# Retention rotation traffic moved to the sync queue, single-buffered head gate, two alternating v staging slots

A Trainium2 kernel in raw Bass, reviewed for correctness before it was run.

## The reference

~~~python
import jax, jax.numpy as jnp
from jax import lax
import numpy as np
D_MODEL = 1024
BATCH = 1
SEQ = 1024
DEPTH = 1
MLA_HEADS = 8
MLA_Q_RANK = 384
MLA_KV_RANK = 256
MLA_NOPE = 128
MLA_ROPE = 64
MLA_V = 128
MLA_WIDTH = MLA_HEADS * MLA_V
RET_HEADS = 4
RET_QK = 256
RET_V = 512
RET_WIDTH = RET_HEADS * RET_V
RET_CHUNK = 128
ATTN_BLOCK = 128
ROPE_THETA = 10000.0
EPS = 1e-6
IN_SIZES = (MLA_Q_RANK, MLA_KV_RANK, MLA_ROPE, MLA_WIDTH,
            RET_HEADS * RET_QK, RET_HEADS * RET_QK, RET_WIDTH, RET_WIDTH,
            D_MODEL, D_MODEL)
IN_TOTAL = 384 + 256 + 64 + 1024 + 1024 + 1024 + 2048 + 2048 + 1024 + 1024
kernel_name = "hybrid_mla_retention_gated_block"
def _split_points():
    pts, acc = [], 0
    for s in IN_SIZES[:-1]:
        acc += s
        pts.append(acc)
    return pts
def rmsnorm(x, g):
    xf = x.astype(jnp.float32)
    r = xf * lax.rsqrt(jnp.mean(xf * xf, axis=-1, keepdims=True) + EPS)
    return (r * g.astype(jnp.float32)).astype(x.dtype)
def rotary(x, positions):
    d = x.shape[-1]
    inv_freq = ROPE_THETA ** (-jnp.arange(0, d, 2, dtype=jnp.float32) / d)
    ang = positions.astype(jnp.float32)[..., None] * inv_freq
    cos = jnp.cos(ang)[:, :, None, :]
    sin = jnp.sin(ang)[:, :, None, :]
    xf = x.astype(jnp.float32)
    x1, x2 = xf[..., : d // 2], xf[..., d // 2:]
    out = jnp.concatenate([x1 * cos - x2 * sin, x2 * cos + x1 * sin], axis=-1)
    return out.astype(x.dtype)
def causal_block_attention(q, k, v):
    B, S, H, Dh = q.shape
    nb = S // ATTN_BLOCK
    scale = Dh ** -0.5
    qb = q.reshape(B, nb, ATTN_BLOCK, H, Dh).transpose(1, 0, 3, 2, 4)
    k_idx = jnp.arange(S)
    def one_block(args):
        qi, i = args
        s = jnp.einsum('bhqd,bkhd->bhqk', qi, k, preferred_element_type=jnp.float32) * scale
        q_idx = i * ATTN_BLOCK + jnp.arange(ATTN_BLOCK)
        mask = k_idx[None, :] <= q_idx[:, None]
        s = jnp.where(mask[None, None], s, -1e30)
        p = jax.nn.softmax(s, axis=-1).astype(v.dtype)
        return jnp.einsum('bhqk,bkhd->bqhd', p, v)
    out = lax.map(one_block, (qb, jnp.arange(nb)))
    return out.transpose(1, 0, 2, 3, 4).reshape(B, S, H, v.shape[-1])
def mla_branch(c_q, c_kv, k_pe, positions, g_q, w_q_up, g_kv, w_kv_up):
    B, S, _ = c_q.shape
    q = (rmsnorm(c_q, g_q) @ w_q_up).reshape(B, S, MLA_HEADS, MLA_NOPE + MLA_ROPE)
    q = jnp.concatenate([q[..., :MLA_NOPE], rotary(q[..., MLA_NOPE:], positions)], axis=-1)
    kv = (rmsnorm(c_kv, g_kv) @ w_kv_up).reshape(B, S, MLA_HEADS, MLA_NOPE + MLA_V)
    k_nope, v = kv[..., :MLA_NOPE], kv[..., MLA_NOPE:]
    k_rope = rotary(k_pe[:, :, None, :], positions)
    k = jnp.concatenate([k_nope, jnp.broadcast_to(k_rope, (B, S, MLA_HEADS, MLA_ROPE))], axis=-1)
    return causal_block_attention(q, k, v).reshape(B, S, MLA_WIDTH)
def retention_branch(q, k, v, positions, g_ret):
    B, S, _ = q.shape
    H, C = RET_HEADS, RET_CHUNK
    n = S // C
    q = rotary(q.reshape(B, S, H, RET_QK), positions)
    k = rotary(k.reshape(B, S, H, RET_QK), positions) * (RET_QK ** -0.5)
    v = v.reshape(B, S, H, RET_V)
    log_gamma = jnp.log1p(-jnp.exp2(-5.0 - jnp.arange(H, dtype=jnp.float32)))
    idx = jnp.arange(C, dtype=jnp.float32)
    diff = idx[:, None] - idx[None, :]
    decay_in = jnp.where(diff >= 0, jnp.exp(log_gamma[:, None, None] * jnp.maximum(diff, 0.0)), 0.0)
    xi = jnp.exp(log_gamma[:, None] * (idx + 1.0))
    zeta = jnp.exp(log_gamma[:, None] * (C - 1.0 - idx))
    gamma_c = jnp.exp(log_gamma * C)
    def to_chunks(t):
        return t.reshape(B, n, C, H, t.shape[-1]).transpose(1, 0, 3, 2, 4).astype(jnp.float32)
    def step(R, chunk):
        qc, kc, vc = chunk
        inner = jnp.einsum('bhqk,bhkd->bhqd', jnp.einsum('bhqd,bhkd->bhqk', qc, kc) * decay_in[None], vc)
        cross = jnp.einsum('bhqd,bhde->bhqe', qc, R) * xi[None, :, :, None]
        R = R * gamma_c[None, :, None, None] + jnp.einsum('bhkd,bhke->bhde', kc * zeta[None, :, :, None], vc)
        return R, inner + cross
    R0 = jnp.zeros((B, H, RET_QK, RET_V), jnp.float32)
    _, out = lax.scan(step, R0, (to_chunks(q), to_chunks(k), to_chunks(v)))
    out = out.transpose(1, 0, 3, 2, 4).reshape(B, S, H, RET_V)
    mu = jnp.mean(out, axis=-1, keepdims=True)
    var = jnp.mean(jnp.square(out - mu), axis=-1, keepdims=True)
    out = ((out - mu) * lax.rsqrt(var + EPS)).reshape(B, S, RET_WIDTH) * g_ret.astype(jnp.float32)
    return out.astype(q.dtype)
def setup_inputs(seed: int = 0) -> dict:
    key = jax.random.key(seed)
    ks = jax.random.split(key, 17)
    f32 = jnp.float32
    def w(k, shape, fan_in):
        return jax.random.normal(k, shape, f32) * (fan_in ** -0.5)
    def gain(k, shape):
        return 1.0 + 0.02 * jax.random.normal(k, shape, f32)
    x = jax.random.normal(ks[0], (BATCH, SEQ, D_MODEL), f32)
    c = jax.random.normal(ks[1], (BATCH, D_MODEL), f32)
    positions = (jnp.arange(SEQ, dtype=jnp.int32)[None, :]
                 + jax.random.randint(ks[2], (BATCH, 1), 0, 1024, dtype=jnp.int32))
    return {
        "x": x,
        "c": c,
        "positions": positions,
        "w_ada": w(ks[3], (DEPTH, D_MODEL, 3 * D_MODEL), D_MODEL),
        "b_ada": 0.02 * jax.random.normal(ks[4], (DEPTH, 3 * D_MODEL), f32),
        "g_pre": gain(ks[5], (DEPTH, D_MODEL)),
        "w_in": w(ks[6], (DEPTH, D_MODEL, IN_TOTAL), D_MODEL),
        "g_q": gain(ks[7], (DEPTH, MLA_Q_RANK)),
        "w_q_up": w(ks[8], (DEPTH, MLA_Q_RANK, MLA_HEADS * (MLA_NOPE + MLA_ROPE)), MLA_Q_RANK),
        "g_kv": gain(ks[9], (DEPTH, MLA_KV_RANK)),
        "w_kv_up": w(ks[10], (DEPTH, MLA_KV_RANK, MLA_HEADS * (MLA_NOPE + MLA_V)), MLA_KV_RANK),
        "g_ret": gain(ks[11], (DEPTH, RET_WIDTH)),
        "w_proj_mla": w(ks[12], (DEPTH, MLA_WIDTH, D_MODEL), MLA_WIDTH),
        "w_proj_ret": w(ks[13], (DEPTH, RET_WIDTH, D_MODEL), RET_WIDTH),
        "w_out": w(ks[14], (DEPTH, D_MODEL, D_MODEL), D_MODEL),
        "g_final": gain(ks[15], (D_MODEL,)),
    }
def reference(x, c, positions, w_ada, b_ada, g_pre, w_in, g_q, w_q_up, g_kv, w_kv_up,
              g_ret, w_proj_mla, w_proj_ret, w_out, g_final):
    pts = _split_points()
    for l in range(DEPTH):
        mod = jax.nn.silu(c) @ w_ada[l] + b_ada[l]
        shift, scale, gate = jnp.split(mod[:, None, :], 3, axis=-1)
        h = rmsnorm(x, g_pre[l]) * (1.0 + scale) + shift
        proj = h @ w_in[l]
        (c_q, c_kv, k_pe, gate_mla, q_ret, k_ret, v_ret, gate_ret,
         merge_mla, merge_ret) = jnp.split(proj, pts, axis=-1)
        y_mla = mla_branch(c_q, c_kv, k_pe, positions, g_q[l], w_q_up[l], g_kv[l], w_kv_up[l])
        y_mla = y_mla * jax.nn.silu(gate_mla)
        y_ret = retention_branch(q_ret, k_ret, v_ret, positions, g_ret[l]) * jax.nn.silu(gate_ret)
        merged = (jax.nn.sigmoid(merge_mla) * (y_mla @ w_proj_mla[l])
                  + jax.nn.sigmoid(merge_ret) * (y_ret @ w_proj_ret[l]))
        x = x + gate * (merged @ w_out[l])
    return rmsnorm(x, g_final)
_drawn_inputs = setup_inputs
def setup_inputs(seed=0):
    import zlib
    import numpy as np
    out = dict(_drawn_inputs(seed))
    spreads = {}
    factors = {'b_ada': 2.751, 'g_pre': 4.631, 'g_q': 8.0, 'g_kv': 8.0, 'g_ret': 8.0, 'g_final': 2.849}
    for name, (base, spread) in spreads.items():
        noise = np.random.default_rng([zlib.crc32(name.encode()), seed]).standard_normal(out[name].shape)
        drawn = base * np.exp(spread * noise) if base else spread * noise
        out[name] = __import__('jax').numpy.asarray(drawn.astype(out[name].dtype))
    for name, factor in factors.items():
        out[name] = (out[name] * factor).astype(out[name].dtype)
    return out
~~~

## The kernel before

This version passed the check below.

Parts that the change does not touch are left out, as marked.

~~~python
from contextlib import ExitStack
import numpy as np
import concourse.bass as bass
from concourse import mybir
F32 = mybir.dt.float32
F32R = mybir.dt.float32r
I32 = mybir.dt.int32
ALU = mybir.AluOpType
ACT = mybir.ActivationFunctionType
AX = mybir.AxisListType
P = 128
S = 1024
D = 1024
KD = D // P
NT = S // P
HALF = 512
EPS = 1e-6
Q_RANK, KV_RANK, ROPE = 384, 256, 64
KQ, KKV = Q_RANK // P, KV_RANK // P
H_MLA, NOPE, V_MLA = 8, 128, 128
SCALE = float(NOPE + ROPE) ** -0.5
H_RET, RET_QK, RET_V = 4, 256, 512
ACT_TILES = 40
MASKED = -2.0 ** 100
# ... lines 25 to 27 left out
ROUNDER = 12582912.0
PI_BELOW = 3.1415925
COL_C, COL_BADA, COL_GPRE, COL_GQ, COL_GKV, COL_GRET = 0, 8, 24, 32, 35, 37
N_COLS = 53
CC_FREQ_RET, CC_FREQ_MLA, CC_SIGN, CC_HALF_PI, CC_EPS = 0, 1, 2, 3, 4
BASE = 16512
KB = 1024
# ... lines 35 to 42 left out
PERSISTENT = 31 * KB // 4
RING_AT, H_HI_AT, H_LO_AT, Z = PERSISTENT, PERSISTENT + 36 * KB, PERSISTENT + 68 * KB, PERSISTENT + 100 * KB
LAT_TILES = KQ + KKV + 1
K_PE = KQ + KKV
RING, FIRST = 3, 3
GATES = 16
RAW, RAW_FIRST = 6, 3
SEQ = [("l", K_PE)] + [("l", n) for n in range(K_PE)]
R_UP = len(SEQ)
# ... lines 52 to 57 left out
R_V = len(SEQ)
V_GROUPS, V_PARTS = H_RET, KD // 2
SEQ += [("r", n) for n in range(V_GROUPS * V_PARTS)]
FILL_UNITS = V_GROUPS * NT
R_MERGE = len(SEQ)
MERGE_LOAD = (1, 4, 5, 7)
MERGE_SPLIT = (2, 5, 7, 10)
# ... lines 65 to 67 left out
R_RET = len(SEQ)
QUADS = KD // 2
RET_PRODUCTS = 7
A11, A12, A21, A22 = range(4)
RAW_BLOCK = (A11, A21, A11, A12, A12, A11, A22)
SECOND_BLOCK = {1: A22, 5: A21}
SUMMED = (1, 2, 3, 5)
KEPT_SUM = (1, 2, 3)
RET_UNITS = RET_PRODUCTS * QUADS
SUM_BANKS, OTHER_BANKS = (6, 7, 5, 3), (1, 2, 4, 0)
ON_OTHER = (1, 3, 4)
GATED = (3, 4, 5, 6)
T_PLACES = 4
T_GROUPS = 4
EARLY_TILES = 4
YR_FROM, SECOND_FROM = 16, 64
OPERAND_FROM, T_FROM, W_SUMS_FROM, COPIED_FROM = (384, 384, 256, 256, 64, 64, 64, 64), 5, 100, 8
C_FULL_FROM, RET_T_FROM = KD, (16 * KD, 16 * KD, 64, 64)
PAIR_CHUNKS = NT // 2
SUMS_FROM, OUT_HI_FROM = 6, 11
GROUPS_SPLIT = ((0, 1), (2,), (3,), ())
GATE_ROW_AT, GATE_ROW_UNIT = 4, 24
OUT_SPLIT = {15: (0,), 23: (1,), 25: (2, 3), 26: (4, 5), 27: (6, 7)}
OUT_ORDER = (1, 3, 5, 7, 0, 2, 4, 6)
SEQ += [("s", u) for u in range(RET_UNITS)]
R_END = len(SEQ)
R_LAST_V = SEQ.index(("v", 3))
OUT_BANKS = [(1, 2), (4, 0), (6, 7), (5, 3)]
T_LOAD = {29: (0, 1), 30: (2,)}
T_SPLIT = {30: (0, 1), 31: (2,)}
FILL_BANKS = (2, 1, 3)
GATE_PAIRS = ACT_TILES // 2
PAIRS = GATE_PAIRS + (4 * H_RET - RAW) // 2
FORMS, FORM_SLOTS = 7, 5
FORM_AT = (24, 16, 28, 20, 32)
SUMS = 4
LAST = FORMS * (PAIRS - 1)
FIRST_FORMS = 3
FIRST_ROUNDED = [("sum", 0), ("form", 0), ("sum", 1), ("sum", 2), ("sum", 3), ("form", 1), ("form", 2)]
FIRST_LOWERED = [("sum", 0), ("form", 0), ("sum", 1), ("sum", 2), ("form", 1), ("form", 2), ("sum", 3)]
STEPS = H_MLA * NT
X_EARLY, X_BANKS = 5, [0, 1, 2, 3, 4, 5, 7]
WEIGHED_ASIDE = (3, 0, 1, 1)
CHUNKS = [1, 1, 1, 1, 2, 2, 2, 2]
BEFORE = [sum(CHUNKS[:i]) for i in range(NT + 1)]
FILL_START = 42
FILL_STEP = [12, 12, 11, 11, 10, 9, 9, 7]
FILL_END = [12, 10, 8]
FILL_LATE = [12, 12, 12, 12]
UNIT = 3 * KD
CHUNK_STEPS = H_RET * NT
class Layer:
    def __init__(self, nc, sem, a, t, d, out, pools):
# ... lines 121 to 133 left out
        self.v_part_lo = [at("w_lo_aside", RING_AT + 8 * KB, [P, D], F32R)] + [self.w_lo[:, (R_V + n) % RING, :] for n in range(RING)]
        def z(name, kb, shape, dt=F32):
            return at(name, int(Z + kb * KB), shape, dt)
        self.ada = z("ada", 0, [P, 4, 2, KD, 256])
# ... lines 138 to 166 left out
        self.latent_root = z("latent_root", 88, [P, 2, S])
        self.rot = z("rot", 16, [P, 4, S])
        self.split_stage = z("split_stage", 76, [P, 3, 2, S], F32R)
        self.v_up_stage = [z("v_up_stage_%d" % n, kb, [P, 2 * HALF], F32R) for n, kb in enumerate((8, 12, 32))]
        self.k_rope = z("k_rope", 8, [P, 2, S], F32R)
        self.q_rope = [z("q_rope_even", 52, [P, S], F32R), z("q_rope_odd", 48, [P, S], F32R)]
        self.q = [z("q_even", 56, [P, 2, S], F32R), z("q_odd", 16, [P, 2, S], F32R)]
        self.k = [z("k_even", 64, [P, 2, S], F32R), z("k_odd", 24, [P, 2, S], F32R)]
        self.prob = z("prob", 88, [P, 2, S])
        self.head_gate = z("head_gate", 40, [P, 2, S])
        self.v = z("v_head", 0, [P, NT, 2, V_MLA], F32R)
        self.pt_hi, self.pt_lo = z("pt_hi", 72, [P, NT, 256], F32R), z("pt_lo", 80, [P, NT, 256], F32R)
        self.y_full = z("y_full", 96, [P, 2, 256])
        self.qk_raw = [z("qk_raw_%d" % n, kb, [P, 4, P]) for n, kb in enumerate((56, 59, 4))]
        self.qk = z("qk_chunk", 62, [P, 2, 8, P], F32R)
        self.rot_raw, self.rot_table = z("rotation_raw", 32, [P, 4, P]), z("rotation_table", 34, [P, 2, P])
        self.by_sine = z("qk_by_sine", 98, [P, 4, P])
        self.v_chunk = [z("v_chunk_%d" % n, kb, [P, 2, RET_V], F32R) for n, kb in enumerate((52, 40, 48))]
        self.gate_chunk = z("gate_chunk", 16, [P, 3, 4, P])
        self.r_hi, self.r_lo = z("state_hi", 24, [P, 2, RET_V], F32R), z("state_lo", 28, [P, 2, RET_V], F32R)
        self.k_tok = z("k_tok", 22, [P, 2, RET_QK], F32R)
        self.i_lo = z("inner_lo", 71, [P, P], F32R)
        self.i_hi = z("inner_hi", 71.5, [P, P], F32R)
        self.y_ret = [z("y_ret_stage_%d" % n, kb, [P, 4, P]) for n, kb in enumerate((36, 38, 32, 34))]
        self.out_n = z("out_n", 44, [P, 2, RET_V])
        self.merge_t = z("merge_t", 72, [P, 2, HALF])
        late_t = z("merge_t_late", 64, [P, 2, HALF])
# ... lines 194 to 257 left out
        self.p = pools.enter_context(nc.psum_tensor("p_banks", [P, 8, HALF], F32))
# ... lines 259 to 498 left out
    def split_weight(self, act, r):
# ... lines 500 to 511 left out
        elif R_UP <= r < R_UP + RING:
            act.wait_ge(self.form_lo, SUMS + FORMS * PAIRS)
            act.wait_ge(self.form_summed, LAST + (3, 5, 7)[r - R_UP])
        elif r >= RING:
# ... lines 516 to 579 left out
        return 2 * g + (g + 3) // 4
    def filled_by(self, step):
        return self.fill_plan[min(step, len(self.fill_plan) - 1)] if step >= 0 else 0
    def units_filled(self, step):
        return sum(self.fill_unit_end(unit) <= self.filled_by(step) for unit in range(FILL_UNITS))
    def parts_used(self, step):
        return sum(2 * UNIT * (4 * g + 3) + 12 * (part + 1) <= self.filled_by(step)
                   for g in range(V_GROUPS - 1) for part in range(V_PARTS))
    def v_slot(self, unit):
        return 2 if unit in (1, FILL_UNITS - 1) else 0
    def v_place(self, unit):
        return self.v_stage[3 if unit == 1 else self.v_slot(unit)]
    def v_stores(self, unit):
        return sum(self.v_slot(n) == self.v_slot(unit) for n in range(unit))
    def ada_steps(self, q):
        return sum(KD - aside for aside in WEIGHED_ASIDE[:q])
    def form_bank(self, pair, n):
        return (5 * pair + n + 3) % 8
    def lowered(self, f):
# ... lines 599 to 637 left out
    def sync(self, sp):
# ... lines 639 to 656 left out
        for n in range(4):
            sp.dma_start(d["mla_tables"][:, :, n, :], self.mla_made[32 * n:32 * n + 32, :, :]).then_inc(self.tables_stored, 16)
        sp.wait_ge(self.tables_stored, 64)
        for n in range(4):
            sp.dma_start(self.mla_tables[32 * n:32 * n + 32, :, :], d["mla_tables"].rearrange("f c t n -> f c (t n)"))\
# ... lines 662 to 673 left out
        sp.wait_ge(self.sines, 4)
        sp.dma_start(d["ret_tables"].rearrange("a p n -> p a n"), self.ret_made[:, :, :]).then_inc(self.tables_stored, 16)
        sp.wait_ge(self.roped, 6)
        sp.dma_start(d["k_rope"], self.k_rope_made[:, :, :].bitcast(F32)).then_inc(self.k_rope_stored, 16)
# ... lines 678 to 680 left out
        for pair in range(PAIRS):
# ... lines 682 to 687 left out
            for n, out in enumerate((1, 0, 2, 3)):
                tile, half = ((0, 0), (1, 1), (1, 0), (0, 1))[out]
                sp.wait_ge(self.evicted, self.latent_evicted + 5 * pair + 2 + n)
                if pair < GATE_PAIRS:
                    sp.dma_start(d["act_t"][2 * pair + tile][:, half * HALF:(half + 1) * HALF], self.out_stage[out])\
                        .then_inc(self.stored[out], 16)
                else:
                    dst = self.raw_tokens(2 * (pair - GATE_PAIRS) + tile)[:, half * NT // 2:(half + 1) * NT // 2, :]
                    sp.dma_start(dst, self.out_stage[out].rearrange("p (m n) -> p m n", n=P)).then_inc(self.stored[out], 16)
        for r in range(R_UP, R_V):
            kind, i = SEQ[r]
            if r == R_LAST_V + 1:
                for n in range(3):
                    sp.wait_ge(self.split_stored[n], self.store_count[n])
                    sp.wait_ge(self.v_up_stored[n], 16 * 4)
                sp.wait_ge(self.tables_stored, 64 + 16)
                sp.wait_ge(self.k_rope_stored, 16)
                sp.dma_start(self.k_rope[:, :, :].bitcast(F32), d["k_rope"]).then_inc(self.tables_loaded, 16)
# ... lines 706 to 712 left out
            elif kind == "x":
                sp.wait_ge(self.evicted, self.raws + i + 1)
                sp.dma_start(self.raw_tokens(4 * H_RET - RAW + i), self.raw_stage[i % 3].rearrange("p (m n) -> p m n", n=P))\
                    .then_inc(self.raw_stored, 16)
            elif kind == "v":
                for pair in range(4):
# ... lines 719 to 722 left out
                                 src.bitcast(F32).rearrange("p (t n) -> p t n", t=2))\
                        .then_inc(self.split_stored_sem(s), 16)
        for n in range(3):
            sp.wait_ge(self.split_stored[n], self.store_count[n])
        sp.wait_ge(self.w_lo_ready, R_V + V_PARTS)
        for slot in range(4):
            sp.wait_ge(self.stored[slot], 16 * PAIRS)
        self.load_head_gate(sp, 0)
        self.load_qk(sp, 1)
        self.load_head_gate(sp, 1)
        self.load_weight(sp, R_V + V_PARTS)
        sp.wait_ge(*self.done[SEQ.index(("q", H_MLA - 1))])
        self.load_weight(sp, R_V + V_PARTS + 1)
        self.sync_attention(sp)
        self.sync_retention(sp)
        self.sync_output(sp)
    def load_pair(self, sp, pair):
        sp.dma_start(self.w_pair[:, pair % 2, :, :], self.a["w_pairs"][pair]).then_inc(self.pair_loaded[pair % 2], 16)
    def store_split(self, sp, s, dst):
# ... lines 742 to 757 left out
            sp.dma_start(self.q_rope[s][32 * q:32 * q + 32, :].bitcast(F32),
                         d["qr_hl"][h // 4, q % 2][row:row + 32, q // 2, :]).then_inc(self.qk_loaded[s], 16)
    def load_v(self, sp, h):
        if h:
            sp.wait_ge(self.pv_done, 4 * h)
        sp.dma_start(self.v[:, :, :, :].rearrange("p t l n -> p t (l n)").bitcast(F32),
                     self.d["v_hl"][h // 2][:, :, h % 2 * 2 * V_MLA:(h % 2 + 1) * 2 * V_MLA])\
            .then_inc(self.v_loaded, 16)
    def load_head_gate(self, sp, h):
        if h >= 2:
            sp.wait_ge(self.y_done, 4 * (h - 1))
        sp.dma_start(self.head_gate[:, h % 2, :], self.d["act_t"][h]).then_inc(self.head_gate_loaded[h % 2], 16)
    def sync_attention(self, sp):
        d = self.d
        parts = 0
        for g in range(STEPS + 4):
            h, i = divmod(g, NT)
            if i == 4 and 1 <= h < H_MLA - 1:
                self.load_qk(sp, h + 1)
            if i == 5 and 1 <= h < H_MLA - 1:
                self.load_head_gate(sp, h + 1)
            while parts < self.parts_used(g - 1):
                if parts + 2 < (V_GROUPS - 1) * V_PARTS:
                    self.load_weight(sp, R_V + V_PARTS + parts + 2)
                parts += 1
            if g >= 4 and g % 2 == 0:
                pair = (g - 4) // 2
                head, q = divmod(pair, NT // 2)
                sp.wait_ge(self.y_done, pair + 1)
                sp.dma_start(d["y_mla"][head][:, 256 * q:256 * q + 256], self.y_full[:, pair % 2, :])\
                    .then_inc(self.y_stored[pair % 2], 16)
            if g == STEPS - 6:
                sp.wait_ge(self.score_done, STEPS - NT)
                for slot in range(4):
                    sp.wait_ge(self.stored[slot], 16 * PAIRS)
                sp.wait_ge(self.raw_stored, 16 * RAW)
                for n in range(2):
                    self.load_qk_chunk(sp, n)
                self.load_v_chunk(sp, 0)
            if g == STEPS - 1:
                sp.wait_ge(self.y_done, 4 * (H_MLA - 1))
                self.load_v_chunk(sp, 1)
            if g == STEPS + 1:
                sp.wait_ge(self.score_done, STEPS)
                self.load_v_chunk(sp, 2)
                for n in range(3):
                    self.load_gate_chunk(sp, n)
                self.load_set0(sp, 0)
            if g == STEPS + 2:
                self.load_qk_chunk(sp, 2)
                self.load_qk_chunk(sp, 3)
                self.load_set0(sp, 1)
    def load_qk_chunk(self, sp, n):
        if n >= 3:
            sp.wait_ge(self.k_turned, n - 2)
            sp.wait_ge(self.qk_lo_ready, n - 2)
        h, m = divmod(n, NT)
        sp.wait_ge(self.rot_stored, 16 * (n + 1))
        sp.dma_start(self.qk_raw[n % 3][:, :, :].rearrange("p c n -> p (c n)"), self.d["qk"][h, m])\
            .then_inc(self.chunk_loaded[n % 3], 16)
    def load_v_chunk(self, sp, n):
        if n >= 3:
            if (n - 3) % NT < NT - 1:
# ... lines 821 to 823 left out
        if n % NT == 0:
            last = NT * (n // NT + 1) - 1
            if n == 0:
                sp.wait_ge(self.v_stored[2], 16)
            for unit in (last - 2, last - 1, last):
                sp.wait_ge(self.v_stored[self.v_slot(unit)], 16 * (self.v_stores(unit) + 1))
        sp.dma_start(self.v_chunk[n % 3][:, :, :].bitcast(F32), self.d["v_ret"][n // NT, n % NT])\
            .then_inc(self.vc_loaded[n % 3], 16)
# ... lines 832 to 916 left out
    def load_set0(self, sp, k):
        if k == 0:
            sp.wait_ge(self.score_done, STEPS)
        elif k == 1:
            sp.wait_ge(self.turned, BEFORE[NT] * H_MLA)
        else:
            sp.wait_ge(*self.part_free(V_GROUPS - 1, k // 2))
# ... lines 924 to 1000 left out
    def gpsimd(self, pool):
# ... lines 1002 to 1019 left out
            nc.gpsimd.tensor_tensor(a12, a12, a11, ALU.subtract).then_inc(self.form_sums, 1)
        for r in range(R_UP, R_V):
            kind, i = SEQ[r]
            if kind == "b":
                pair = self.rot_pair[r]
                pool.wait_ge(self.rot_made, 4 * pair + 3)
                nc.gpsimd.tensor_tensor(rot[:, 0, :], rot[:, 0, :], rot[:, 2, :], ALU.subtract).then_inc(self.rot_added, 1)
                pool.wait_ge(self.rot_made, 4 * pair + 4)
                nc.gpsimd.tensor_tensor(rot[:, 3, :], rot[:, 3, :], rot[:, 1, :], ALU.add).then_inc(self.rot_added, 1)
        pool.wait_ge(self.v_up_stored[2], 16 * 4)
        pool.wait_ge(self.tables_stored, 64 + 16)
        for slot in range(4):
            pool.wait_ge(self.stored[slot], 16 * PAIRS)
        pool.wait_ge(self.raw_stored, 16 * RAW)
        self.load_rotation(pool, 0)
        units = 0
        for g in range(STEPS + 4):
            while units < self.units_filled(g - 1):
                self.store_fill(pool, units)
                units += 1
            if g % 2 and g // 2 < CHUNK_STEPS:
                self.rotate_chunk(pool, g // 2)
        for k in range(1, CHUNK_STEPS, 2):
            self.token_sums(pool, k)
            if k == 3:
                for unit in range(units, FILL_UNITS):
                    self.store_fill(pool, unit)
        self.gpsimd_output(pool)
    def token_sums(self, pool, k):
        nc = self.nc
        before = SUMS_FROM + 4 * (k // 2)
# ... lines 1051 to 1073 left out
                if product == 1:
                    ins = nc.gpsimd.tensor_tensor(kept, raw, second, ALU.add)
                elif product == 5:
                    ins = nc.gpsimd.tensor_tensor(raw, raw, second, ALU.subtract)
                else:
                    pool.wait_ge(self.w_lo_ready, R_RET + QUADS * (product - 1) + quad + 1)
                    first, other = (kept, raw) if product == 2 else (raw, kept)
                    ins = nc.gpsimd.tensor_tensor(kept, first, other, ALU.subtract)
                ins.then_inc(self.w_sums, 1)
    def load_rotation(self, pool, n):
        h, m = divmod(n, NT)
        pool.dma_start(self.rot_raw[:, :, :].rearrange("p c n -> p (c n)"), self.d["qk"][h, m]).then_inc(self.rot_loaded, 16)
        pool.dma_start(self.rot_table[:, :, :], self.d["ret_tables"].rearrange("a p n -> p a n")[:, :, m * P:(m + 1) * P])\
            .then_inc(self.rot_loaded, 16)
    def rotate_chunk(self, pool, n):
        h, m = divmod(n, NT)
        raw, by_sine = self.rot_raw, self.by_sine
        cos, sin = (self.rot_table[:, c:c + 1, :].broadcast_to([P, 4, P]) for c in range(2))
        pool.wait_ge(self.rot_loaded, 32 * (n + 1))
        if n == 0:
            pool.wait_ge(self.v_stored[2], 16)
        else:
            pool.wait_ge(self.rot_stored, 16 * n)
        self.nc.gpsimd.tensor_tensor(by_sine[:, :, :], raw[:, :, :], sin, ALU.mult).then_inc(self.qk_step, 1)
        self.nc.gpsimd.tensor_tensor(raw[:, :, :], raw[:, :, :], cos, ALU.mult).then_inc(self.qk_step, 1)
        pool.wait_ge(self.qk_step, 4 * n + 2)
        self.nc.gpsimd.tensor_tensor(by_sine[:, 2:4, :], raw[:, 0:2, :], by_sine[:, 2:4, :], ALU.subtract).then_inc(self.qk_step, 1)
        self.nc.gpsimd.tensor_tensor(by_sine[:, 0:2, :], raw[:, 2:4, :], by_sine[:, 0:2, :], ALU.add).then_inc(self.qk_step, 1)
        pool.wait_ge(self.qk_step, 4 * n + 4)
        pool.dma_start(self.d["qk"][h, m], by_sine[:, :, :].rearrange("p c n -> p (c n)")).then_inc(self.rot_stored, 16)
        if n + 1 < CHUNK_STEPS:
            self.load_rotation(pool, n + 1)
    def store_fill(self, queue, unit):
        queue.wait_ge(self.v_lo_ready, unit + 1)
        queue.dma_start(self.d["v_ret"][unit // NT, unit % NT], self.v_place(unit)[:, :, :].bitcast(F32))\
            .then_inc(self.v_stored[self.v_slot(unit)], 16)
    def scalar(self, act):
        nc, a, t = self.nc, self.a, self.t
        consts, cols = t["consts"], t["cols"]
        act.dma_start(consts[:, :], a["consts"]).then_inc(self.cols_loaded, 16)
        quarters = a["positions"].rearrange("(t n) -> t n", t=4)
# ... lines 1115 to 1167 left out
        for r in range(R_UP):
# ... lines 1169 to 1177 left out
            if r == 3:
                act.wait_ge(self.tables_stored, 64 + 16)
                for kind, n in FIRST_ROUNDED[:SUMS + 1]:
                    if kind == "form":
# ... lines 1182 to 1207 left out
        for r in range(R_UP, R_V):
# ... lines 1209 to 1223 left out
            elif kind == "x":
                act.wait_ge(*self.done[r])
                if i >= RAW_FIRST:
                    act.wait_ge(self.raw_stored, 16 * RAW_FIRST)
                    act.wait_ge(self.split_lo_ready, self.splits[SEQ.index(("b", 1))] + 2)
                elif not i:
                    for slot in range(2):
                        act.wait_ge(self.stored[slot], 16 * PAIRS)
                nc.scalar.activation(self.raw_stage[i % 3][:, :], self.two_banks(r), ACT.Copy).then_inc(self.evicted, 1)
            if kind not in "qk":
# ... lines 1234 to 1279 left out
    def activate_pair(self, act, f):
# ... lines 1281 to 1291 left out
        if n == 4:
            source = self.p[:, self.form_bank(pair, 0), :]
            act.wait_ge(self.form_summed, f + 1)
            if pair:
                act.wait_ge(self.stored[0], 16 * pair)
        else:
            act.wait_ge(self.pair_done, SUMS + 5 * pair + (0, 3, 4, 5)[out])
        if H_MLA <= 2 * pair < H_MLA + GATES:
            tile = 2 * pair - H_MLA + (0, 1, 1, 0)[out]
            self.nc.scalar.activation(self.out_stage[out], source, ACT.Silu).then_inc(self.gate_scaled, 1)
            act.wait_ge(self.gate_scaled, 4 * (pair - H_MLA // 2) + (1, 0, 2, 3).index(out) + 1)
            col = COL_GRET + tile
            ins = self.nc.scalar.activation(self.out_stage[out], self.out_stage[out], ACT.Copy,
# ... lines 1305 to 1312 left out
    def sines_of(self, act, b):
# ... lines 1314 to 1317 left out
        if not b:
            act.wait_ge(self.tables_stored, 64)
        made = (self.ret_made, self.mla_made)[b]
        nc.scalar.activation(made[:, 1, :], ang, ACT.Sin).then_inc(self.sines, 1)
# ... lines 1322 to 1324 left out
    def split_hi(self, act, s, src, heads=False):
        if s < 3:
            for out in (2, 3):
                act.wait_ge(self.stored[out], 16 * PAIRS)
            if s:
                act.wait_ge(self.lat_step, (13, 16)[s - 1])
        elif s in self.v_splits:
            i, pair = self.v_splits[s]
            if i:
                act.wait_ge(self.v_up_stored[pair], 16 * i)
        else:
            act.wait_ge(self.split_stored[self.slot_of[s]], self.stores_before[s])
# ... lines 1337 to 1374 left out
            if g == STEPS - 1:
                self.high_qk(act, 0)
            if g == STEPS + 1:
                self.high_chunk(act, 0)
                self.high_qk(act, 1)
    def evict_fill(self, act, unit):
        act.wait_ge(self.fill_summed, unit + 1)
        if unit == 0:
            act.wait_ge(self.raw_stored, 16 * RAW)
        elif unit == 1:
            for slot in range(3):
                act.wait_ge(self.split_stored[slot], self.store_count[slot])
        if self.v_stores(unit):
            act.wait_ge(self.v_stored[self.v_slot(unit)], 16 * self.v_stores(unit))
        self.nc.scalar.activation(self.v_place(unit)[:, 0, :], self.p[:, FILL_BANKS[unit % 3], :], ACT.Copy,
                                  scale=self.t["ret_cols"][:, unit:unit + 1]).then_inc(self.v_hi_ready, 1)
    def high_qk(self, act, n):
        act.wait_ge(self.chunk_loaded[n % 3], 16 * (n // 3 + 1))
        if n >= 2:
            act.wait_ge(self.out_done, n - 1)
        self.nc.scalar.activation(self.qk[:, n % 2, 0:4, :], self.qk_raw[n % 3][:, 0:4, :], ACT.Copy).then_inc(self.qk_hi_ready, 1)
    def low_qk(self, dve, n):
        dve.wait_ge(self.qk_hi_ready, n + 1)
        self.nc.vector.tensor_tensor(self.qk[:, n % 2, 4:8, :], self.qk_raw[n % 3][:, 0:4, :],
                                     self.qk[:, n % 2, 0:4, :].bitcast(F32), ALU.subtract).then_inc(self.qk_lo_ready, 1)
    def high_chunk(self, act, n):
        act.wait_ge(self.k_turned, n + 1)
# ... lines 1402 to 1408 left out
    def scalar_retention(self, act):
        nc, p, t = self.nc, self.p, self.t
        units = 0
        for n in range(CHUNK_STEPS):
# ... lines 1413 to 1415 left out
            act.wait_ge(self.stats_done, 5 * n + 2)
            nc.scalar.activation(self.ret_root[:, cell], self.mean_var[:, s, 1:2], ACT.Sqrt,
                                 scale=t["ret_cols"][:, CHUNK_STEPS + n:CHUNK_STEPS + n + 1],
                                 bias=t["consts"][:, CC_EPS:CC_EPS + 1]).then_inc(self.rooted, 1)
            if m < NT - 1:
                act.wait_ge(self.state_done, self.states_before(n) + 1)
                for half in range(2):
                    nc.scalar.activation(self.r_hi[:, half, :], p[:, 6 + half, :], ACT.Copy).then_inc(self.r_hi_ready, 1)
            act.wait_ge(self.stats_done, 5 * n + 5)
            if n >= 2:
                act.wait_ge(self.out_turned, n - 1)
            nc.scalar.activation(self.out_n[:, s, :], p[:, 4, :], ACT.Identity, scale=self.ret_rstd[:, cell],
                                 bias=self.ret_shift[:, cell]).then_inc(self.ret_normed, 1)
            if n + 1 < CHUNK_STEPS:
                self.high_chunk(act, n + 1)
            if n + 2 < CHUNK_STEPS:
                self.high_qk(act, n + 2)
            if n == len(FILL_LATE) - 1:
                for unit in range(FILL_UNITS - 2, FILL_UNITS):
# ... lines 1435 to 1553 left out
    def rot_products(self, dve, r):
# ... lines 1555 to 1557 left out
        if first and not i:
            dve.wait_ge(self.raw_stored, 16 * RAW_FIRST)
        elif first:
            dve.wait_ge(self.split_lo_ready, self.splits[SEQ.index(("b", i - 1))] + 2)
        tables = (self.cos_mla, self.sin_mla)
        for part in range(2):
            self.nc.vector.tensor_tensor(self.rot[:, part + (0 if first else 2), :], self.two_banks(r),
                                         tables[part if first else 1 - part], ALU.mult).then_inc(self.rot_made, 1)
    def vector(self, dve):
        nc, t, latent = self.nc, self.t, self.latent
# ... lines 1568 to 1729 left out
    def pair_outputs(self, dve, f):
# ... lines 1731 to 1738 left out
        if n == 2:
            dve.wait_ge(self.evicted, self.latent_evicted + 5 * pair + 1)
            if pair:
                dve.wait_ge(self.stored[3], 16 * pair)
            nc.vector.tensor_tensor(fourth, bank, self.first_product[:, :], ALU.add).then_inc(self.pair_done, 1)
        elif n == 3:
            dve.wait_ge(self.pair_done, done + 1)
            if pair:
                dve.wait_ge(self.stored[2], 16 * pair)
            nc.vector.tensor_tensor(third, bank, fourth, ALU.add).then_inc(self.pair_done, 1)
            dve.wait_ge(self.pair_done, done + 2)
            if pair:
                dve.wait_ge(self.stored[1], 16 * pair)
            nc.vector.tensor_tensor(second, self.p[:, self.form_bank(pair, 1), :], third, ALU.add)\
                .then_inc(self.pair_done, 1)
# ... lines 1754 to 1757 left out
    def lower_fill(self, dve, unit):
        dve.wait_ge(self.v_hi_ready, unit + 1)
        stage = self.v_place(unit)
        self.nc.vector.scalar_tensor_tensor(out=stage[:, 1, :], in0=self.p[:, FILL_BANKS[unit % 3], :],
                                            scalar=self.t["ret_cols"][:, unit:unit + 1], in1=stage[:, 0, :].bitcast(F32),
                                            op0=ALU.mult, op1=ALU.subtract).then_inc(self.v_lo_ready, 1)
    def vector_attention(self, dve):
        nc, p = self.nc, self.p
        units = parts = 0
        for g in range(STEPS + 4):
# ... lines 1768 to 1784 left out
            if g >= 4 and g % 2 == 0:
                pair = (g - 4) // 2
                h, q = divmod(pair, NT // 2)
                dve.wait_ge(self.pv_done, pair + 1)
                if q == 0:
                    dve.wait_ge(self.head_gate_loaded[h % 2], 16 * (h // 2 + 1))
                if pair >= 2:
                    dve.wait_ge(self.y_stored[pair % 2], 16 * (pair // 2))
                elif pair == 0:
                    dve.wait_ge(self.v_stored[2], 16)
                nc.vector.tensor_tensor(self.y_full[:, pair % 2, :], p[:, 0, 0:256],
                                        self.head_gate[:, h % 2, 256 * q:256 * q + 256], ALU.mult).then_inc(self.y_done, 1)
            if self.filled_ahead(g) and units < self.units_filled(g - 1):
                self.lower_fill(dve, units)
                units += 1
            if g < STEPS:
                dve.wait_ge(self.exp_done, g + 1)
                nc.vector.reciprocal(self.recip[:, cell], self.row_sum[:, cell]).then_inc(self.recip_done, 1)
                dve.wait_ge(self.recip_done, g + 1)
                nc.vector.tensor_scalar(self.prob[:, g % 2, 0:width], self.prob[:, g % 2, 0:width],
                                        self.recip[:, cell], None, ALU.mult).then_inc(self.prob_done, 1)
            while units < self.units_filled(g - 1):
                self.lower_fill(dve, units)
# ... lines 1808 to 1825 left out
    def merge_unit(self, dve, unit):
# ... lines 1827 to 1832 left out
        nc.vector.scalar_tensor_tensor(out=out, in0=gate, scalar=1.0, in1=self.p[:, self.merge_bank(unit), :],
                                       op0=ALU.add, op1=ALU.mult).then_inc(self.merge_added, 1)
    def merge_bank(self, unit):
        return 1 + unit % 2
# ... lines 1837 to 1860 left out
    def low_chunk(self, dve, n):
# ... lines 1862 to 1865 left out
        first, second = (p[:, self.inner_bank(n), part * P:part * P + P] for part in range(2))
        nc.vector.tensor_tensor(self.inner[:, :], first, self.t["causal_kq"][:, :], ALU.mult).then_inc(self.masked, 1)
        nc.vector.tensor_tensor(second, second, self.t["causal_kq"][:, :], ALU.mult).then_inc(self.masked, 1)
        dve.wait_ge(self.masked, 3 * n + 2)
        nc.vector.tensor_tensor(first, second, self.inner[:, :], ALU.add).then_inc(self.masked, 1)
# ... lines 1871 to 1876 left out
    def vector_retention(self, dve):
        nc, p, t = self.nc, self.p, self.t
        units = 0
        for n in range(CHUNK_STEPS):
# ... lines 1881 to 1897 left out
            nc.vector.tensor_scalar(self.ret_rstd[:, cell], self.ret_rstd[:, cell], 1.0, t["ret_cols"][:, col:col + 1],
                                    ALU.mult, ALU.mult).then_inc(self.stats_done, 1)
            dve.wait_ge(self.stats_done, 5 * n + 4)
            nc.vector.tensor_scalar(self.ret_shift[:, cell], self.mean_var[:, s, 0:1], -1.0, self.ret_rstd[:, cell],
                                    ALU.mult, ALU.mult).then_inc(self.stats_done, 1)
            if m < NT - 1:
                for half in range(2):
                    dve.wait_ge(self.r_hi_ready, 2 * self.states_before(n) + half + 1)
                    nc.vector.tensor_tensor(self.r_lo[:, half, :], p[:, 6 + half, :], self.r_hi[:, half, :].bitcast(F32),
                                            ALU.subtract).then_inc(self.r_lo_ready, 1)
            if n + 1 < CHUNK_STEPS:
                self.low_chunk(dve, n + 1)
            dve.wait_ge(self.out_turned, n + 1)
            dve.wait_ge(self.gc_loaded[n % 3], 16 * (n // 3 + 1))
            if n in (2, 3):
                dve.wait_ge(self.qk_step, 4 * CHUNK_STEPS)
            elif n >= 4:
                dve.wait_ge(*(self.store_done(self.sums_12_stored, n - 4) if n % 2 else self.store_done(self.sums_34_stored, n - 3)))
            nc.vector.tensor_tensor(self.y_ret[n % 4][:, :, :], p[:, 0, :].rearrange("p (a n) -> p a n", n=P),
                                    self.gate_chunk[:, n % 3, :, :], ALU.mult).then_inc(self.yr_done, 1)
            if n + 2 < CHUNK_STEPS:
                self.low_qk(dve, n + 2)
            if n == len(FILL_LATE) - 1:
                for unit in range(FILL_UNITS - 2, FILL_UNITS):
                    self.lower_fill(dve, unit)
# ... lines 1923 to 1940 left out
    def weigh_gate(self, dve, k):
# ... lines 1942 to 1948 left out
        nc.vector.scalar_tensor_tensor(out=self.gate[:, :], in0=self.gate_w[:, k % 2, :], scalar=self.silu_c[:, k:k + 1],
                                       in1=self.gate[:, :], op0=ALU.mult, op1=ALU.add).then_inc(self.gate_step, 1)
    def vector_output(self, dve):
        nc, p = self.nc, self.p
# ... lines 1953 to 1980 left out
        for n in range(NT):
            s = n % 2
            for half in range(2):
# ... lines 1984 to 1989 left out
                nc.vector.tensor_tensor(self.final[:, s, cut], p[:, self.out_bank(n, half), :], self.gate[:, cut],
                                        ALU.mult).then_inc(self.out_step, 1)
                dve.wait_ge(self.out_step, 4 * n + 2 * half + 1 + (n == NT - 1 and half))
                dve.wait_ge(self.res_loaded[s], 16 * (n // 2 + 1))
# ... lines 1994 to 2005 left out
            for half in range(n == NT - 1, 2):
                cut = slice(half * HALF, (half + 1) * HALF)
                nc.vector.scalar_tensor_tensor(out=self.res[:, s, cut], in0=self.final[:, s, cut],
                                               scalar=self.rstd[:, s:s + 1], in1=self.g_final[:, cut],
                                               op0=ALU.mult, op1=ALU.mult).then_inc(self.out_finished, 1)
    def tensor(self, pe):
        nc, t, p = self.nc, self.t, self.p
# ... lines 2013 to 2476 left out
def build(nc, a, out):
    with ExitStack() as ctx:
        def sem(name):
            return ctx.enter_context(nc.semaphore(name))
        def scratch(name, shape, dt=F32):
            return nc.dram_tensor(name, shape, dt, kind="Internal").ap()
# ... lines 2483 to 2542 left out
def kernel(**inputs):
# ... lines 2544 to 2590 left out
    for name, value in arrays.items():
        value = arrays[name] = np.ascontiguousarray(value)
        aps[name] = nc.dram_tensor("in_" + name, value.shape, mybir.dt.from_np(value.dtype), kind="ExternalInput").ap()
# ... lines 2594 to 2596 left out
    out = nc.dram_tensor("out", (S, D), F32, kind="ExternalOutput").ap()
# ... lines 2598 to 2601 left out
~~~

## The change

The change moves the DMAs that fetch and store each rotated q/k chunk from the GpSimd queue to the sync queue, so that GpSimd only computes the rotation and stores the filled v units. The head gate becomes a single buffer, reloaded once the previous head's last product is done. This frees space for the rotation buffers, and their old place serves as a second v staging slot, so consecutive v units can alternate between two slots. The v-chunk places and the guards on reused memory are rearranged to match.

~~~diff
--- before.py
+++ after.py
@@ -172,17 +172,17 @@
         self.q_rope = [z("q_rope_even", 52, [P, S], F32R), z("q_rope_odd", 48, [P, S], F32R)]
         self.q = [z("q_even", 56, [P, 2, S], F32R), z("q_odd", 16, [P, 2, S], F32R)]
         self.k = [z("k_even", 64, [P, 2, S], F32R), z("k_odd", 24, [P, 2, S], F32R)]
         self.prob = z("prob", 88, [P, 2, S])
-        self.head_gate = z("head_gate", 40, [P, 2, S])
+        self.head_gate = z("head_gate", 40, [P, S])
         self.v = z("v_head", 0, [P, NT, 2, V_MLA], F32R)
         self.pt_hi, self.pt_lo = z("pt_hi", 72, [P, NT, 256], F32R), z("pt_lo", 80, [P, NT, 256], F32R)
         self.y_full = z("y_full", 96, [P, 2, 256])
         self.qk_raw = [z("qk_raw_%d" % n, kb, [P, 4, P]) for n, kb in enumerate((56, 59, 4))]
         self.qk = z("qk_chunk", 62, [P, 2, 8, P], F32R)
-        self.rot_raw, self.rot_table = z("rotation_raw", 32, [P, 4, P]), z("rotation_table", 34, [P, 2, P])
+        self.rot_raw, self.rot_table = z("rotation_raw", 44, [P, 4, P]), z("rotation_table", 46, [P, 2, P])
         self.by_sine = z("qk_by_sine", 98, [P, 4, P])
-        self.v_chunk = [z("v_chunk_%d" % n, kb, [P, 2, RET_V], F32R) for n, kb in enumerate((52, 40, 48))]
+        self.v_chunk = [z("v_chunk_%d" % n, kb, [P, 2, RET_V], F32R) for n, kb in enumerate((52, 48, 40))]
         self.gate_chunk = z("gate_chunk", 16, [P, 3, 4, P])
         self.r_hi, self.r_lo = z("state_hi", 24, [P, 2, RET_V], F32R), z("state_lo", 28, [P, 2, RET_V], F32R)
         self.k_tok = z("k_tok", 22, [P, 2, RET_QK], F32R)
         self.i_lo = z("inner_lo", 71, [P, P], F32R)
@@ -585,9 +585,9 @@
     def parts_used(self, step):
         return sum(2 * UNIT * (4 * g + 3) + 12 * (part + 1) <= self.filled_by(step)
                    for g in range(V_GROUPS - 1) for part in range(V_PARTS))
     def v_slot(self, unit):
-        return 2 if unit in (1, FILL_UNITS - 1) else 0
+        return 2 if unit in (1, FILL_UNITS - 1) else unit % 2
     def v_place(self, unit):
         return self.v_stage[3 if unit == 1 else self.v_slot(unit)]
     def v_stores(self, unit):
         return sum(self.v_slot(n) == self.v_slot(unit) for n in range(unit))
@@ -728,9 +728,8 @@
         for slot in range(4):
             sp.wait_ge(self.stored[slot], 16 * PAIRS)
         self.load_head_gate(sp, 0)
         self.load_qk(sp, 1)
-        self.load_head_gate(sp, 1)
         self.load_weight(sp, R_V + V_PARTS)
         sp.wait_ge(*self.done[SEQ.index(("q", H_MLA - 1))])
         self.load_weight(sp, R_V + V_PARTS + 1)
         self.sync_attention(sp)
@@ -763,20 +762,18 @@
         sp.dma_start(self.v[:, :, :, :].rearrange("p t l n -> p t (l n)").bitcast(F32),
                      self.d["v_hl"][h // 2][:, :, h % 2 * 2 * V_MLA:(h % 2 + 1) * 2 * V_MLA])\
             .then_inc(self.v_loaded, 16)
     def load_head_gate(self, sp, h):
-        if h >= 2:
-            sp.wait_ge(self.y_done, 4 * (h - 1))
-        sp.dma_start(self.head_gate[:, h % 2, :], self.d["act_t"][h]).then_inc(self.head_gate_loaded[h % 2], 16)
+        if h:
+            sp.wait_ge(self.y_done, 4 * h)
+        sp.dma_start(self.head_gate[:, :], self.d["act_t"][h]).then_inc(self.head_gate_loaded[h % 2], 16)
     def sync_attention(self, sp):
         d = self.d
         parts = 0
         for g in range(STEPS + 4):
             h, i = divmod(g, NT)
             if i == 4 and 1 <= h < H_MLA - 1:
                 self.load_qk(sp, h + 1)
-            if i == 5 and 1 <= h < H_MLA - 1:
-                self.load_head_gate(sp, h + 1)
             while parts < self.parts_used(g - 1):
                 if parts + 2 < (V_GROUPS - 1) * V_PARTS:
                     self.load_weight(sp, R_V + V_PARTS + parts + 2)
                 parts += 1
@@ -785,29 +782,47 @@
                 head, q = divmod(pair, NT // 2)
                 sp.wait_ge(self.y_done, pair + 1)
                 sp.dma_start(d["y_mla"][head][:, 256 * q:256 * q + 256], self.y_full[:, pair % 2, :])\
                     .then_inc(self.y_stored[pair % 2], 16)
+                if q == NT // 2 - 1 and head < H_MLA - 1:
+                    self.load_head_gate(sp, head + 1)
+            if g >= 2 and g % 2 == 0:
+                self.move_rotation(sp, g // 2 - 1)
             if g == STEPS - 6:
                 sp.wait_ge(self.score_done, STEPS - NT)
                 for slot in range(4):
                     sp.wait_ge(self.stored[slot], 16 * PAIRS)
                 sp.wait_ge(self.raw_stored, 16 * RAW)
                 for n in range(2):
                     self.load_qk_chunk(sp, n)
                 self.load_v_chunk(sp, 0)
-            if g == STEPS - 1:
-                sp.wait_ge(self.y_done, 4 * (H_MLA - 1))
-                self.load_v_chunk(sp, 1)
             if g == STEPS + 1:
                 sp.wait_ge(self.score_done, STEPS)
-                self.load_v_chunk(sp, 2)
+                self.load_v_chunk(sp, 1)
                 for n in range(3):
                     self.load_gate_chunk(sp, n)
                 self.load_set0(sp, 0)
             if g == STEPS + 2:
                 self.load_qk_chunk(sp, 2)
                 self.load_qk_chunk(sp, 3)
+                sp.wait_ge(self.y_done, 4 * H_MLA)
+                self.load_v_chunk(sp, 2)
                 self.load_set0(sp, 1)
+    def move_rotation(self, sp, n):
+        if n:
+            h, m = divmod(n - 1, NT)
+            sp.wait_ge(self.qk_step, 4 * n)
+            sp.dma_start(self.d["qk"][h, m], self.by_sine[:, :, :].rearrange("p c n -> p (c n)")).then_inc(self.rot_stored, 16)
+        if n < CHUNK_STEPS:
+            h, m = divmod(n, NT)
+            if n == 0:
+                for slot in range(4):
+                    sp.wait_ge(self.stored[slot], 16 * PAIRS)
+            elif m == 0 and h == H_RET // 2:
+                sp.wait_ge(self.raw_stored, 16 * RAW)
+            sp.dma_start(self.rot_raw[:, :, :].rearrange("p c n -> p (c n)"), self.d["qk"][h, m]).then_inc(self.rot_loaded, 16)
+            sp.dma_start(self.rot_table[:, :, :], self.d["ret_tables"].rearrange("a p n -> p a n")[:, :, m * P:(m + 1) * P])\
+                .then_inc(self.rot_loaded, 16)
     def load_qk_chunk(self, sp, n):
         if n >= 3:
             sp.wait_ge(self.k_turned, n - 2)
             sp.wait_ge(self.qk_lo_ready, n - 2)
@@ -1025,21 +1040,15 @@
                 pool.wait_ge(self.rot_made, 4 * pair + 3)
                 nc.gpsimd.tensor_tensor(rot[:, 0, :], rot[:, 0, :], rot[:, 2, :], ALU.subtract).then_inc(self.rot_added, 1)
                 pool.wait_ge(self.rot_made, 4 * pair + 4)
                 nc.gpsimd.tensor_tensor(rot[:, 3, :], rot[:, 3, :], rot[:, 1, :], ALU.add).then_inc(self.rot_added, 1)
-        pool.wait_ge(self.v_up_stored[2], 16 * 4)
-        pool.wait_ge(self.tables_stored, 64 + 16)
-        for slot in range(4):
-            pool.wait_ge(self.stored[slot], 16 * PAIRS)
-        pool.wait_ge(self.raw_stored, 16 * RAW)
-        self.load_rotation(pool, 0)
         units = 0
         for g in range(STEPS + 4):
             while units < self.units_filled(g - 1):
                 self.store_fill(pool, units)
                 units += 1
-            if g % 2 and g // 2 < CHUNK_STEPS:
-                self.rotate_chunk(pool, g // 2)
+            if g >= 3 and g % 2:
+                self.rotate_chunk(pool, g // 2 - 1)
         for k in range(1, CHUNK_STEPS, 2):
             self.token_sums(pool, k)
             if k == 3:
                 for unit in range(units, FILL_UNITS):
@@ -1079,15 +1088,9 @@
                     pool.wait_ge(self.w_lo_ready, R_RET + QUADS * (product - 1) + quad + 1)
                     first, other = (kept, raw) if product == 2 else (raw, kept)
                     ins = nc.gpsimd.tensor_tensor(kept, first, other, ALU.subtract)
                 ins.then_inc(self.w_sums, 1)
-    def load_rotation(self, pool, n):
-        h, m = divmod(n, NT)
-        pool.dma_start(self.rot_raw[:, :, :].rearrange("p c n -> p (c n)"), self.d["qk"][h, m]).then_inc(self.rot_loaded, 16)
-        pool.dma_start(self.rot_table[:, :, :], self.d["ret_tables"].rearrange("a p n -> p a n")[:, :, m * P:(m + 1) * P])\
-            .then_inc(self.rot_loaded, 16)
     def rotate_chunk(self, pool, n):
-        h, m = divmod(n, NT)
         raw, by_sine = self.rot_raw, self.by_sine
         cos, sin = (self.rot_table[:, c:c + 1, :].broadcast_to([P, 4, P]) for c in range(2))
         pool.wait_ge(self.rot_loaded, 32 * (n + 1))
         if n == 0:
@@ -1098,12 +1101,8 @@
         self.nc.gpsimd.tensor_tensor(raw[:, :, :], raw[:, :, :], cos, ALU.mult).then_inc(self.qk_step, 1)
         pool.wait_ge(self.qk_step, 4 * n + 2)
         self.nc.gpsimd.tensor_tensor(by_sine[:, 2:4, :], raw[:, 0:2, :], by_sine[:, 2:4, :], ALU.subtract).then_inc(self.qk_step, 1)
         self.nc.gpsimd.tensor_tensor(by_sine[:, 0:2, :], raw[:, 2:4, :], by_sine[:, 0:2, :], ALU.add).then_inc(self.qk_step, 1)
-        pool.wait_ge(self.qk_step, 4 * n + 4)
-        pool.dma_start(self.d["qk"][h, m], by_sine[:, :, :].rearrange("p c n -> p (c n)")).then_inc(self.rot_stored, 16)
-        if n + 1 < CHUNK_STEPS:
-            self.load_rotation(pool, n + 1)
     def store_fill(self, queue, unit):
         queue.wait_ge(self.v_lo_ready, unit + 1)
         queue.dma_start(self.d["v_ret"][unit // NT, unit % NT], self.v_place(unit)[:, :, :].bitcast(F32))\
             .then_inc(self.v_stored[self.v_slot(unit)], 16)
@@ -1380,8 +1379,10 @@
     def evict_fill(self, act, unit):
         act.wait_ge(self.fill_summed, unit + 1)
         if unit == 0:
             act.wait_ge(self.raw_stored, 16 * RAW)
+        elif unit == 3:
+            act.wait_ge(self.v_up_stored[2], 16 * 4)
         elif unit == 1:
             for slot in range(3):
                 act.wait_ge(self.split_stored[slot], self.store_count[slot])
         if self.v_stores(unit):
@@ -1421,9 +1422,11 @@
                 act.wait_ge(self.state_done, self.states_before(n) + 1)
                 for half in range(2):
                     nc.scalar.activation(self.r_hi[:, half, :], p[:, 6 + half, :], ACT.Copy).then_inc(self.r_hi_ready, 1)
             act.wait_ge(self.stats_done, 5 * n + 5)
-            if n >= 2:
+            if n == 0:
+                act.wait_ge(self.qk_step, 4 * CHUNK_STEPS)
+            elif n >= 2:
                 act.wait_ge(self.out_turned, n - 1)
             nc.scalar.activation(self.out_n[:, s, :], p[:, 4, :], ACT.Identity, scale=self.ret_rstd[:, cell],
                                  bias=self.ret_shift[:, cell]).then_inc(self.ret_normed, 1)
             if n + 1 < CHUNK_STEPS:
@@ -1792,9 +1795,9 @@
                     dve.wait_ge(self.y_stored[pair % 2], 16 * (pair // 2))
                 elif pair == 0:
                     dve.wait_ge(self.v_stored[2], 16)
                 nc.vector.tensor_tensor(self.y_full[:, pair % 2, :], p[:, 0, 0:256],
-                                        self.head_gate[:, h % 2, 256 * q:256 * q + 256], ALU.mult).then_inc(self.y_done, 1)
+                                        self.head_gate[:, 256 * q:256 * q + 256], ALU.mult).then_inc(self.y_done, 1)
             if self.filled_ahead(g) and units < self.units_filled(g - 1):
                 self.lower_fill(dve, units)
                 units += 1
             if g < STEPS:
@@ -1909,9 +1912,9 @@
                 self.low_chunk(dve, n + 1)
             dve.wait_ge(self.out_turned, n + 1)
             dve.wait_ge(self.gc_loaded[n % 3], 16 * (n // 3 + 1))
             if n in (2, 3):
-                dve.wait_ge(self.qk_step, 4 * CHUNK_STEPS)
+                dve.wait_ge(self.v_stored[1], 16 * sum(self.v_slot(unit) == 1 for unit in range(FILL_UNITS)))
             elif n >= 4:
                 dve.wait_ge(*(self.store_done(self.sums_12_stored, n - 4) if n % 2 else self.store_done(self.sums_34_stored, n - 3)))
             nc.vector.tensor_tensor(self.y_ret[n % 4][:, :, :], p[:, 0, :].rearrange("p (a n) -> p a n", n=P),
                                     self.gate_chunk[:, n % 3, :, :], ALU.mult).then_inc(self.yr_done, 1)
~~~

## The check

The check is the build for the chip, then a run in the instruction-level simulator with its race detector on. The run must end, and the outputs must be finite and agree with the reference within bounds. The ways it can end:

A. it passes
B. a data race: two accesses to the same memory (SBUF, PSUM or DRAM) that nothing orders, a PSUM bank conflict among them
C. a semaphore race: a wait that different increments can meet, or an increment or clear that is not ordered with a wait and can change what the wait sees
D. deadlock or hang: instructions wait on each other for ever, whether the build finds the cycle, the simulator stops, or the run times out
E. NaN or inf turns up in an output or on the way
F. wrong values: finite, but they differ from the reference by more than the check allows
G. a read of memory that was never written or still holds another tile's data, or an access out of bounds
H. the build refuses the kernel: no space, an operand or instruction that the hardware rules do not allow, or a check of the builder such as low-precision accumulation
I. the chip stops the program with an error

## The review, before the run

Constants: `STEPS` = 8·8 = 64, `CHUNK_STEPS` = 4·8 = 32, and the attention loops of sync and GpSimd run `g` = 0..67.

**Rotation hand-off, the riskiest part.** Sync calls `self.move_rotation(sp, g // 2 - 1)` for even g ≥ 2.
- g = 2..66 gives n = 0..32.
- Trip n stores chunk n−1 after `sp.wait_ge(self.qk_step, 4 * n)`.
- Loads are issued only under `if n < CHUNK_STEPS`. That is 32 pairs of DMAs, so `rot_loaded` ends at 32·32 = 1024.

GpSimd now runs `if g >= 3 and g % 2: self.rotate_chunk(pool, g // 2 - 1)`.
- g = 3 gives chunk 0, and g = 65 gives chunk 31, the last one.
- g = 67 also satisfies the condition and gives `rotate_chunk(pool, 32)`.
- The old line had the bound `g // 2 < CHUNK_STEPS`; the new one has none, and `rotate_chunk` has no guard inside.
- Its first wait is `pool.wait_ge(self.rot_loaded, 32 * (n + 1))`, which is 1056 for n = 32. The visible code never raises the semaphore above 1024.

GpSimd therefore stops at g = 67 and never reaches `token_sums` or the late `store_fill` units. In retention, DVE at n ≥ 4 waits for `sums_12_stored` / `sums_34_stored`, and the chunks of the last head wait for `v_stored` of units 30 and 31. Nothing else supplies these, so the run cannot end. No index goes out of range while building trip 32, because the `divmod` was removed from `rotate_chunk`.

**Could something fail earlier?**
- `rot_raw` / `rot_table` reload: ordered after GpSimd's reads by `qk_step` 4n. Safe.
- `by_sine` rewrite: waits `rot_stored` 16·n. The store waits for all four steps of its chunk. Safe.
- Cycle between sync and GpSimd: chunk n−1 runs at GpSimd's g−1, and sync at even g ≥ 4 already waits for DVE's trip g through `y_done`. No new cycle before g = 67.
- DRAM source of chunk 0: `stored` is waited for all four slots. From chunk 1 on, `qk_step` also implies `raw_stored`: `by_sine` waits for unit 1's store, and ACT evicted unit 0 after `raw_stored`. Sync already waited for `tables_stored` 80 before loading `k_rope`.
- Places 44–47 KB: formerly the second head-gate buffer, which sync filled at an earlier point, so they are free. `out_n` at 44–48 waits `qk_step` 128 at n = 0. That value is reached at g = 65.
- Head gate: reload of head h waits `y_done` 4h. DVE waits `head_gate_loaded[h % 2]` at q = 0, and the counts match.
- `v_chunk` 1 at 48 KB is loaded after `score_done` 64, which frees `q_rope_odd`. `v_chunk` 2 at 40 KB is loaded after `y_done` 32, which frees the gate.
- v slots: slot 1 holds odd units 3..29, which is 14 units. Each eviction waits for the previous store of its slot. Unit 3 waits for `v_up_stored[2]`. `load_v_chunk` waits for the last three units of a head, which covers slots 0 and 1 for head 0, plus `v_stored[2]` for unit 1.
- `y_ret` at n = 2, 3 waits `v_stored[1]` 224, supplied by stores issued inside the attention loop.
- The address of `v_stage[1]` is not shown. The new guards agree with 32–36 KB, the old rotation place. This is the main residual race risk.
- Semaphore ownership: `rot_loaded` and `rot_stored` are now raised only from the sync queue, and on each of them one chunk is in flight at a time.
- Numerics: the arithmetic, shapes and dtypes of the rotation, gate and v paths are unchanged.

Least trusted place: the GpSimd loop condition at g = 67.

A 3%, B 4%, C 1%, D 89%, E 0.5%, F 1%, G 0.5%, H 1%, I 0%.
Forecast: D.

## The result

The version deadlocked.

~~~text
DeadlockException: Deadlock detected!
simulate(): machine quiescent with 20 timeline(s) still parked — deadlock:
  core 0 I-1071: parked on SemWait { wait: SyncWait { sync_type: semaphore, id: 155, ant_name: Some("k_pe_roped_then_token_sums_done"), wait_mode: sem_ge_imm, wait_value: Some(8), wait_reg: None }, receive_overhead_ns: 0 }
  core 0 I-15074: parked on SemWait { wait: SyncWait { sync_type: semaphore, id: 210, ant_name: Some("qk_lo_ready"), wait_mode: sem_ge_imm, wait_value: Some(7), wait_reg: None }, receive_overhead_ns: 12 }
  core 0 I-2264: parked on SemWait { wait: SyncWait { sync_type: semaphore, id: 206, ant_name: Some("rotation_chunk_loaded"), wait_mode: sem_ge_imm, wait_value: Some(1056), wait_reg: None }, receive_overhead_ns: 8 }
  core 0 I-4515: parked on SemWait { wait: SyncWait { sync_type: semaphore, id: 222, ant_name: Some("stats_done"), wait_mode: sem_ge_imm, wait_value: Some(27), wait_reg: None }, receive_overhead_ns: 8 }
  core 0 I-4517: parked on DeviceAcquire { device: Engine { engine: Activation, component: WAIT_STAGE }, role: OTHER, parts: DeviceParts { mask: 65535, mode: 0 } }
  core 0 I-4518: parked on DeviceAcquire { device: Engine { engine: Activation, component: WAIT_STAGE }, role: OTHER, parts: DeviceParts { mask: 65535, mode: 0 } }
  core 0 I-4520: parked on DeviceAcquire { device: Engine { engine: Activation, component: WAIT_STAGE }, role: OTHER, parts: DeviceParts { mask: 65535, mode: 0 } }
  core 0 I-7483: parked on SemWait { wait: SyncWait { sync_type: semaphore, id: 109, ant_name: Some("ada_loaded_2_then_sums_3_4_0_stored"), wait_mode: sem_ge_imm, wait_value: Some(32), wait_reg: None }, receive_overhead_ns: 7 }
  core 0 I-7485: parked on DeviceAcquire { device: Engine { engine: DVE, component: WAIT_STAGE }, role: OTHER, parts: DeviceParts { mask: 65535, mode: 0 } }
  core 0 I-7487: parked on DeviceAcquire { device: Engine { engine: DVE, component: WAIT_STAGE }, role: OTHER, parts: DeviceParts { mask: 65535, mode: 0 } }
  core 0 I-7489: parked on DeviceAcquire { device: Engine { engine: DVE, component: WAIT_STAGE }, role: OTHER, parts: DeviceParts { mask: 65535, mode: 0 } }
  core 0 I-7491: parked on DeviceAcquire { device: Engine { engine: DVE, component: WAIT_STAGE }, role: OTHER, parts: DeviceParts { mask: 65535, mode: 0 } }
  core 0 I-7493: parked on DeviceAcquire { device: Engine { engine: DVE, component: WAIT_STAGE }, role: OTHER, parts: DeviceParts { mask: 65535, mode: 0 } }
[cut]
~~~

## The repair

A later version passed the same check. Against the failing version:

~~~diff
--- before.py
+++ after.py
@@ -1040,19 +1040,19 @@
                 pool.wait_ge(self.rot_made, 4 * pair + 3)
                 nc.gpsimd.tensor_tensor(rot[:, 0, :], rot[:, 0, :], rot[:, 2, :], ALU.subtract).then_inc(self.rot_added, 1)
                 pool.wait_ge(self.rot_made, 4 * pair + 4)
                 nc.gpsimd.tensor_tensor(rot[:, 3, :], rot[:, 3, :], rot[:, 1, :], ALU.add).then_inc(self.rot_added, 1)
         units = 0
         for g in range(STEPS + 4):
             while units < self.units_filled(g - 1):
                 self.store_fill(pool, units)
                 units += 1
-            if g >= 3 and g % 2:
+            if g % 2 and 1 <= g // 2 <= CHUNK_STEPS:
                 self.rotate_chunk(pool, g // 2 - 1)
         for k in range(1, CHUNK_STEPS, 2):
             self.token_sums(pool, k)
             if k == 3:
                 for unit in range(units, FILL_UNITS):
                     self.store_fill(pool, unit)
         self.gpsimd_output(pool)
     def token_sums(self, pool, k):
         nc = self.nc
~~~

## Why

**The fault.** The change shifts the GpSimd loop by one chunk but drops its upper bound.

- Before: `if g % 2 and g // 2 < CHUNK_STEPS:` with `self.rotate_chunk(pool, g // 2)`.
- After: `if g >= 3 and g % 2:` with `self.rotate_chunk(pool, g // 2 - 1)`.

The loop is `for g in range(STEPS + 4)`, so g runs to 67. The odd trips from 3 to 67 make 33 calls, for chunks 0 to 32. There are only `CHUNK_STEPS` = 32 chunks.

**The arithmetic.** Sync calls `move_rotation` on even g from 2 to 66, for n = 0 to 32. It loads only under `if n < CHUNK_STEPS:`. Each load is two DMAs of 16, so `rot_loaded` ends at 32·32 = 1024. The extra call, `rotate_chunk(pool, 32)`, begins with `pool.wait_ge(self.rot_loaded, 32 * (n + 1))`, which is 1056. The tool shows I-2264 parked on `rotation_chunk_loaded` with `wait_value: Some(1056)`. Only n = 32, that is g = 67, gives this value.

**How the rest stops.** In GpSimd's program the parked wait is in the last trip of the attention loop. `token_sums` comes after that loop, so it never starts.

- In DVE's program, chunk n = 4 of `vector_retention` reaches `self.store_done(self.sums_34_stored, n - 3)` before its `y_ret` product. I-7483 is parked on `ada_loaded_2_then_sums_3_4_0_stored` at 32, which fits that wait. The body of `store_done` is left out.
- In ScalarE's program, chunk n = 5 has `act.wait_ge(self.stats_done, 5 * n + 2)`, which is 27, the value of I-4515. The statistics of chunk n = 5 belong to DVE's next trip, after its n = 4 product; their first lines are left out.
- The seventh `qk_lo_ready` increment is the `low_qk(dve, n + 2)` at n = 4, also after that product. I-15074 wants 7.
- I-1071 wants `k_pe_roped_then_token_sums_done` at 8. With `SUMS_FROM` = 6, this fits the first two sums of `token_sums(pool, 1)`. The waiter is probably sync, about to store those sums.

So the waits run back to GpSimd, which waits for an increment that no instruction makes. This is no cycle: the root is one count that cannot be met.

**The repair.** Its only changed line is `if g % 2 and 1 <= g // 2 <= CHUNK_STEPS:`. Odd g from 3 to 65 pass and give chunks 0 to 31. At g = 67, `g // 2` is 33 and the call is skipped. GpSimd then goes on to `token_sums`.

This cures the cause, because chunk 32 does not exist. Lowering the awaited value would not have been a cure. The extra trip would then have rewritten `by_sine`, and also `rot_raw` at 44 KB, where `out_n` may already lie by then (not run).

Every other line of the change stands unaltered in the passing version: the single head gate, the alternating v slots, the moved places and the new guards. None of them causes this hang.

**Not settled.** The list is cut after 13 of 20 parked items. The message does not name the engines of I-1071 and I-15074; what is said of these two rests on their values and on code order.

## On a chip

It would hang on a chip too, since GpSimd would wait for a count of 1056 on a semaphore that the code raises only to 1024. This rests on the code and on the Trainium skill's "Debugging Trainium Hangs", which lists unsatisfiable semaphore waits among the causes of hangs; no chip run is shown.

## The review in hindsight

The review was right. The deciding step was to enumerate both sides of the hand-off over every trip. Sync gives n = 0 to 32 with loads only below 32, while GpSimd's condition also admits g = 67. Setting 1056 against 1024 then gave the exact wait value in the tool's message. Comparing the old condition with the new one showed that the bound `g // 2 < CHUNK_STEPS` had gone.

It also named a downstream stop correctly: DVE at n ≥ 4, waiting for the stored sums. The other consequence it listed, units 30 and 31 missing for the last head, is true of the code but lies later than the point where the run stopped.

Its residual worry, the unshown address of `v_stage[1]`, is answered as far as the check goes: the repaired version passed with that placement unchanged.

## What to carry to other kernels

When a producer moves to another queue and the consumer's loop is shifted to keep a lag, list the first and last trip of both loops and compare the total increments with the largest awaited value. In a loop with drain trips, such as `range(STEPS + 4)`, check for each piece of work inside it what the last trip does as well as the first, and bound the work where it must end earlier. In a deadlock report, look first for a wait whose value exceeds everything the code can ever add; the other parked waits may only follow from it.
